# A change to a kernel

A Trainium2 kernel in raw Bass. Each change is traced through the code before it is run; then its result is given, and at the end why.

## The inputs

From the reference program:

~~~python
D_MODEL = 1024
BATCH = 1
SEQ = 1024
DEPTH = 1
DEC_BATCH = 8
DEC_SEQ = 8
PAST_LEN = 2048
PAGE_SIZE = 128
HEAD_DIM = 64
N_HEADS = 8
N_KV_HEADS = 2
ATTN_WIDTH = N_HEADS * HEAD_DIM
KV_WIDTH = N_KV_HEADS * HEAD_DIM
ROPE_DIM = HEAD_DIM // 4
ROPE_THETA = 500000.0
IDX_HEADS = 8
IDX_DIM = 64
TOPK_MAX = 256
QBLK = 128
POOL_WIDTH = D_MODEL - ATTN_WIDTH
POOL_WINDOWS = (2, 4, 8, 16)
POOL_GROUP = POOL_WIDTH // len(POOL_WINDOWS)
POOL_STATE = max(POOL_WINDOWS) - 1
MIX_WIDTH = POOL_WIDTH + ATTN_WIDTH
IN_SPLITS = (POOL_WIDTH, ATTN_WIDTH, KV_WIDTH, KV_WIDTH, IDX_HEADS * IDX_DIM, IDX_DIM, IDX_HEADS)
IN_WIDTH = POOL_WIDTH + ATTN_WIDTH + 2 * KV_WIDTH + IDX_HEADS * IDX_DIM + IDX_DIM + IDX_HEADS
N_GROUPS = 4
EXPERTS_PER_GROUP = 8
N_EXPERTS = N_GROUPS * EXPERTS_PER_GROUP
EXPERT_TOPK = 2
EXPERT_HIDDEN = 256
MOE_BLOCK = 128
NORM_EPS = 1e-6
kernel_name = 'hybrid_pool_dsa_hmoe_step'
_drawn_inputs = setup_inputs
def setup_inputs(seed: int = 0) -> dict:
    key = jax.random.key(seed)
    ks = jax.random.split(key, 24)
    n_pages = PAST_LEN // PAGE_SIZE
    n_pool = (DEC_BATCH * n_pages * 5) // 4
    f32 = jnp.float32
    nrm = lambda k, shape, s: jax.random.normal(k, shape, f32) * s
    page_table = jax.random.permutation(ks[6], n_pool)[:DEC_BATCH * n_pages].reshape(DEC_BATCH, n_pages).astype(jnp.int32)
    return {
        'x_prompt': nrm(ks[0], (BATCH, SEQ, D_MODEL), 1.0),
        'x_sample': nrm(ks[1], (DEC_BATCH, DEC_SEQ, D_MODEL), 1.0),
        'cache_k': nrm(ks[2], (DEPTH, n_pool, PAGE_SIZE, N_KV_HEADS, HEAD_DIM), 1.0),
        'cache_v': nrm(ks[3], (DEPTH, n_pool, PAGE_SIZE, N_KV_HEADS, HEAD_DIM), 1.0),
        'cache_idx_k': nrm(ks[4], (DEPTH, n_pool, PAGE_SIZE, IDX_DIM), 1.0),
        'state_pool': nrm(ks[5], (DEPTH, DEC_BATCH, POOL_STATE, POOL_WIDTH), 1.0),
        'page_table': page_table,
        'norm_mix_g': 1.0 + nrm(ks[7], (DEPTH, D_MODEL), 0.05),
        'w_in': nrm(ks[8], (DEPTH, D_MODEL, IN_WIDTH), D_MODEL ** -0.5),
        'pool_w': nrm(ks[9], (DEPTH, len(POOL_WINDOWS), POOL_GROUP, POOL_GROUP), POOL_GROUP ** -0.5),
        'pool_scale': 1.0 + nrm(ks[10], (DEPTH, POOL_WIDTH), 0.1),
        'w_out': nrm(ks[11], (DEPTH, MIX_WIDTH, D_MODEL), MIX_WIDTH ** -0.5),
        'norm_ffn_g': 1.0 + nrm(ks[12], (DEPTH, D_MODEL), 0.05),
        'router_group_w': nrm(ks[13], (DEPTH, D_MODEL, N_GROUPS), D_MODEL ** -0.5),
        'router_group_b': nrm(ks[14], (DEPTH, N_GROUPS), 0.01),
        'router_expert_w': nrm(ks[15], (DEPTH, D_MODEL, N_EXPERTS), D_MODEL ** -0.5),
        'router_expert_b': nrm(ks[16], (DEPTH, N_EXPERTS), 0.01),
        'expert_w_gate': nrm(ks[17], (DEPTH, N_EXPERTS, D_MODEL, EXPERT_HIDDEN), D_MODEL ** -0.5),
        'expert_w_up': nrm(ks[18], (DEPTH, N_EXPERTS, D_MODEL, EXPERT_HIDDEN), D_MODEL ** -0.5),
        'expert_w_down': nrm(ks[19], (DEPTH, N_EXPERTS, EXPERT_HIDDEN, D_MODEL), EXPERT_HIDDEN ** -0.5),
        'final_norm_g': 1.0 + nrm(ks[20], (D_MODEL,), 0.05),
    }
def setup_inputs(seed=0):
    import zlib
    import numpy as np
    out = dict(_drawn_inputs(seed))
    spreads = {}
    factors = {'router_group_b': 3.865, 'router_expert_b': 3.827}
    for name, (base, spread) in spreads.items():
        noise = np.random.default_rng([zlib.crc32(name.encode()), seed]).standard_normal(out[name].shape)
        drawn = base * np.exp(spread * noise) if base else spread * noise
        out[name] = __import__('jax').numpy.asarray(drawn.astype(out[name].dtype))
    for name, factor in factors.items():
        out[name] = (out[name] * factor).astype(out[name].dtype)
    return out
~~~

## The kernel

This version passes the check below. Parts that the changes do not touch are left out, as marked.

~~~python
from contextlib import ExitStack
import numpy as np
import concourse.bass as bass
from concourse import mybir
F32 = mybir.dt.float32
BF16 = mybir.dt.bfloat16
U32 = mybir.dt.uint32
I32 = mybir.dt.int32
ALU = mybir.AluOpType
ACT = mybir.ActivationFunctionType
AX = mybir.AxisListType
P = 128
D = 1024
KC = D // P
# ... lines 15 to 18 left out
NTOK = SEQ + SR
TILES = NT + 1
PAST, PAGE = 2048, 128
NPG = PAST // PAGE
SLOTS = PAST // P
# ... lines 24 to 34 left out
NE = NG * EPG
HID = 256
CAP = 96
OVB = 2 * NTOK // CAP
OVB += -OVB % 8
NBLK = NE + OVB
# ... lines 41 to 96 left out
def program(nc, x_prompt, x_sample, cache_k, cache_v, cache_idx_k, state_pool, page_table, norm_mix_g, w_in,
# ... lines 98 to 102 left out
    with ctx:
        def sem(name):
            return ctx.enter_context(nc.semaphore(name))
        TOTAL = 53200
        mem = ctx.enter_context(nc.sbuf_tensor("mem", [P, TOTAL], F32))
        ps = ctx.enter_context(nc.psum_tensor("ps", [P, 8, 512], F32))
        at = [0]
        def cut(n, shape=None, dt=F32):
            lo = at[0]
            at[0] += n
            assert at[0] <= TOTAL, at[0]
            v = mem[:, lo:lo + n]
            if dt is not F32:
                v = v.bitcast(dt)
            if shape:
                names = "abcd"[:len(shape)]
                v = v.rearrange(f"p ({' '.join(names)}) -> p {' '.join(names)}", **dict(zip(names, shape)))
            return v
# ... lines 121 to 123 left out
        gb = cut(D)
# ... lines 125 to 135 left out
        sc_at = at[0]
# ... lines 137 to 157 left out
        assert at[0] <= TOTAL - 1024
        at[0] = TOTAL - 1024
        qiT = cut(2 * 512, (2, 4, P))
        kin = [v.rearrange("p (s d) -> p s d", s=SLOTS) for v in (rl[:, :, :].rearrange("p a b -> p (a b)"), mem[:, TOTAL - 1024:TOTAL])]
        at[0] = w1_at
        uB = cut(2 * UT, (2, UT))
        uS = cut(4 * SB * (ST + HALO), (4, SB, ST + HALO))
        sumA = cut(736)
        sumB = cut(736)
        dT = cut(2 * BLK, (2, BLK))
        pw = cut(4 * P, (4, P))
        stt_in = cut(512)
        ut = cut(512)
        uC = cut(4 * SR, (4, SR))
        assert at[0] <= w1_end
        at[0] = mix_at
        xb = cut(3 * D, (3, D))
        assert at[0] <= mask_at_word
        at[0] = persistent
        rt = cut(1400)
        rw = cut(KC * 36, (KC, 36))
        wout = cut(8 * D, (8, D))
        sel_at = at[0]
        SCs = cut(LS)
        sG = cut(LS // 2, None, BF16)
        sT = cut(LS // 2, None, BF16)
        sJ = cut(LS // 2, None, BF16)
        smask = cut(LS // 2, None, BF16)
        region = at[0]
        kiTs = cut(2 * 1024, (2, 8, P))
        rs = cut(2 * HLS, (2, HLS))
        zslots = cut(NBLK * 16, None, I32)
        WD = cut(SB * (P + ST))
        assert at[0] <= TOTAL
        at[0] = region
        Sm = cut(4 * 1024, (2, 2, 1024))
        PT = cut(2 * 1024, (2, 8, P))
        hb = cut(2 * D, (2, D))
        x2 = cut(2 * D, (2, D))
        x2T = cut(D, (KC, P))
        inv_wide = rl[:, 1, :]
        Osb = kiT[:, 0:512]
        mixA = cut(512, (4, P))
        at[0] = region
        mixS = cut(4 * SR, (4, SR))
        Os = cut(P)
        KTs = cut(2 * PAST, (2, PAST))
        Ps = cut(LS)
        PTs = cut((SLOTS + 1) * P, (SLOTS + 1, P))
        last_rows = cut(SLOTS * P)
        gx = cut(NT * (NG + 1))
        gxe = cut(NT * (NG + 1))
        g4 = cut(NT * NG, (NT, NG))
        gpen = cut(NT * NG, (NT, NG))
        gbest, gat, best1, at1, best2, at2, gsum, gdiv = (cut(NT) for _ in range(8))
# ... lines 213 to 218 stand in the diff
        A8 = cut(NT * NE, (NT, NE))
        PRE8 = cut(NT * NE, (NT, NE))
        assert at[0] <= sel_at + LS + 3 * (LS // 2)
        at[0] = at_end
        def row_buffer(lo):
            return mem[:, lo:lo + SLOTS * P].rearrange("p (s d) -> p s d", d=P)
        Kin = [row_buffer(sc_at), row_buffer(sc_at + SLOTS * P), row_buffer(mask_at_word)]
        Vin = [row_buffer(sc_at + 2 * SLOTS * P), row_buffer(sel_at), row_buffer(sel_at + SLOTS * P),
               last_rows.rearrange("p (s d) -> p s d", d=P)]
        Vnew = mem[0:ST, spare_at:spare_at + SB * P].rearrange("t (b n) -> t b n", b=SB)
        assert at[0] <= TOTAL
        at[0] = early
        rows_at = TOTAL - 2 * OSLOTS * D
        wgu, wdn = [], []
        for start, end in ((q_at, mix_at), (mask_at_word, rl_end), (rows_at, rows_at + OSLOTS * D),
                           (rows_at + OSLOTS * D, rows_at + 2 * OSLOTS * D)):
            at[0] = start
            wgu.append(cut(2 * KC * HID, (2, KC, HID)))
            wdn.append(cut(2 * D, (2, D)))
            assert at[0] <= end
        at[0] = persistent + 1400
        xg = cut(2 * D, (2, D))
        xgT = cut(2 * KC * CAP, (2, KC, CAP))
        sg = cut(2 * 2 * CAP, (2, 2 * CAP))
        hT = cut(2 * 2 * CAP, (2, 2, CAP))
        assert at[0] <= TOTAL
        hc = cut(TILES * D, (TILES, D))
        sq = cut(D // 2, None, BF16)
        assert at[0] <= rows_at
        at[0] = rows_at
        o1 = cut(OSLOTS * D, (OSLOTS, D))
        o2 = cut(OSLOTS * D, (OSLOTS, D))
        at[0] = mix_at
        ob = cut(2 * D, (2, D))
        assert at[0] <= mask_at_word
        L8 = con[:, CC["cos"][0]:CC["cos"][0] + NT * 36].rearrange("p (i n) -> p i n", n=36)
        def const(name, rows=P):
            lo, hi = CC[name]
            return con[0:rows, lo:hi]
        def ident(n):
            return con[0:n, CC["ident"][0]:CC["ident"][0] + n]
        def cs(name, i, rows):
            lo = CC[name][0] + i * ROPE
            return con[0:rows, lo:lo + ROPE]
        def rows(i):
            return SR if i == NT else P
        ssq, std, rstd = stat[:, 0:9], stat[:, 9:18], stat[:, 18:27]
        lo_, hi_, mid_, midh_ = (stat[:, 30 + 7 * j:37 + 7 * j] for j in range(4))
        bounds_ = stat[:, 30:44].rearrange("p (a c) -> p a c", a=2)
        cnt_, need_ = stat[:, 219:226], stat[:, 240:247]
        moved_ = stat[:, 226:240].rearrange("p (a c) -> p a c", a=2)
        mx, nb = stat[:, 60:68], stat[:, 68:76]
        esum, einv = stat[:, 76:92], stat[:, 92:108]
        ssq2, std2, rstd2 = stat[:, 108:117], stat[:, 117:126], stat[:, 126:135]
        wsc = stat[:, 135:143]
        pt_i = stat[:, 143:151].bitcast(I32)
        pidx = stat[:, 151:159].bitcast(U32)
        smx, snb, sesum, seinv = (stat[:, 160 + 8 * j:168 + 8 * j] for j in range(4))
        ssq3, std3, rstd3 = stat[:, 192:201], stat[:, 201:210], stat[:, 210:219]
        rt_at = [0]
        def rcut(n, dt=F32):
            rt_at[0] += n
            v = rt[:, rt_at[0] - n:rt_at[0]]
            return v if dt is F32 else v.bitcast(dt)
        bias36 = rcut(36)
        L = rcut(36)
        G8 = rcut(8)
# ... lines 286 to 301 left out
        first = rcut(2 * TILES, U32).rearrange("p (i k) -> p i k", k=2)
# ... lines 303 to 305 left out
        ovb = rcut(OVB + 1, I32)
        ovf = rcut(OVB + 1)
        slot_tok = rcut(NBLK, U32)
# ... lines 309 to 323 left out
        h_dram = nc.dram_tensor("h_rows", (NTOK, D), F32, kind="Internal").ap()
        xn_dram = nc.dram_tensor("xn_rows", (NTOK, D), F32, kind="Internal").ap()
        w_dram = nc.dram_tensor("index_weights", (SR, NH), F32, kind="Internal").ap()
        slot_dram = nc.dram_tensor("slot_tokens", (NBLK * CAP + 2 * NTOK, 16), I32, kind="Internal").ap()
        eo_dram = nc.dram_tensor("expert_rows", (NBLK * CAP, D), F32, kind="Internal").ap()
# ... lines 329 to 332 left out
        SPP = PAGE // SLOTS
# ... lines 334 to 446 left out
        SAME = {"2aACC": "1B4", "2aTR0": "1T0", "2aTR1": "1T1", "2aPS0": "1S0", "2aPS1": "1S1", "2aPS2": "1B5"}
        filled, emptied, use = {}, {}, {}
        for tag, parts, seq in (("1", PART, order), ("2a", P2A, orderA), ("2b", P2B, orderB), ("2c", P2C, orderC)):
            seen = {}
            for q in parts:
                if tag + q in SAME:
                    before = SAME[tag + q]
                    filled[tag + q], emptied[tag + q] = filled[before], emptied[before]
                    seen[q] = use[before[:1]][before[1:]]
                else:
                    filled[tag + q], emptied[tag + q] = sem(f"filled_{tag}_{q}"), sem(f"emptied_{tag}_{q}")
            for q, key in seq:
                use[tag, q, key] = seen.get(q, 0)
                seen[q] = seen.get(q, 0) + 1
            use[tag] = seen
        def claim(pe, tag, q, key):
            if use[tag, q, key]:
                pe.wait_ge(emptied[tag + q], use[tag, q, key])
        def settle(pe, tag):
            for q, n in use[tag].items():
                pe.wait_ge(emptied[tag + q], n)
        def take(eng, tag, q, key):
            eng.wait_ge(filled[tag + q], use[tag, q, key] + 1)
        def copied(eng, tag, q, key):
            eng.wait_ge(emptied[tag + q], use[tag, q, key] + 1)
        consts_in = sem("consts_in")
        small_in = sem("small_in")
        w_in_in = [sem(f"w_in_in{c}") for c in range(4)]
        x_in = [sem(f"x_in{s}") for s in range(3)]
        state_in = sem("state_in")
        dve_step, pool_step = sem("dve_step"), sem("pool_step")
        init_done = sem("init_done")
        ssq_ready, std_ready, rstd_ready, xn_ready = sem("ssq_ready"), sem("std_ready"), sem("rstd_ready"), sem("xn_ready")
        zq_ready = sem("zq_ready")
        z_ready, kv_out, d_ready, u_out, score_added = sem("z_ready"), sem("kv_out"), sem("d_ready"), sem("u_out"), sem("score_added")
        head_select_in = sem("head_select_in")
        phase1 = sem("phase1_done")
        state_out = sem("state_out")
        wscr_out, wsc_in, pt_in = sem("index_weights_out"), sem("index_weights_in"), sem("page_table_in")
        pidx_ready = sem("page_rows_ready")
        ki_in = [sem(f"ki_in{s}") for s in range(2)]
        sample_step = sem("sample_step")
        sec_done, smask_ready = sem("weighted_done"), sem("smask_ready")
        weights_spread = sem("weights_spread")
        phase2a = sem("phase2a_done")
        wout_in, rw_in, gb_in = sem("wout_in"), sem("router_in"), sem("ffn_norm_in")
        s_masked, s_exp, av_done = sem("scores_masked"), sem("probs_ready"), sem("values_summed")
        xr_in, h_out, x2_out = ([sem(f"{n}{s}") for s in range(2)] for n in ("residual_in", "h_out", "x2_out"))
        ssq2_ready, std2_ready, x2_ready, A_ready, ASUM_ready = (
            sem("ssq2_ready"), sem("std2_ready"), sem("x2_ready"), sem("A_ready"), sem("ASUM_ready"))
        logits_split, gexp_ready = sem("logits_split"), sem("gexp_ready")
        prompts_done = sem("prompt_tiles_done")
        K_in, V_in = [sem(f"K_in{s}") for s in range(3)], [sem(f"V_in{s}") for s in range(4)]
        masks_ready = sem("prompt_masks_ready")
        inv_ready, o_kept = sem("inverse_sums_ready"), sem("outputs_kept")
        Vnew_in = sem("Vnew_in")
        smax_ready, sinv_ready = sem("smax_ready"), sem("sinv_ready")
        toki_ready, slots_cleared, dest_ready, slots_out, slots_in = (
            sem("toki_ready"), sem("slots_cleared"), sem("dest_ready"), sem("slots_out"), sem("slots_in"))
        first_ready, ov_slots = sem("first_slots_ready"), sem("overflow_slots")
        phase2 = sem("phase2_done")
        we_in = [sem(f"expert_weights_in{w}") for w in range(WSLOTS)]
        xg_in, eo_out = ([sem(f"{n}{s}") for s in range(2)] for n in ("xg_in", "eo_out"))
        xT_filled, xT_emptied = [sem(f"xT_filled{c}") for c in range(2)], [sem(f"xT_emptied{c}") for c in range(2)]
        gu_filled, hid_ready = sem("gate_up_filled"), sem("hidden_ready")
        silu_ready = sem("silu_ready")
        dn_filled, dn_emptied = [sem(f"down_filled{c}") for c in range(2)], [sem(f"down_emptied{c}") for c in range(2)]
        ov_w, ov_x, ov_pe, ov_act, ov_dve, ov_out = (sem(f"overflow_{n}") for n in ("weights_in", "rows_in", "pe", "act", "dve", "out"))
        experts_done = sem("experts_done")
        o_in = [sem(f"o_in{s}") for s in range(OQ)]
        hc_in, y_ready, y_out = sem("h_and_norm_in"), sem("y_ready"), sem("y_out")
        ysum_ready, ssq3_ready, std3_ready = sem("ysum_ready"), sem("ssq3_ready"), sem("std3_ready")
        prompt_units = [n for n in range(TILES) if UNITS[n] != "S"]
        block = ctx.enter_context(nc.Block())
        def tiles_out(eng, sems, n):
            for s in range(2):
                eng.wait_ge(sems[s], 16 * ((n + 1 - s) // 2))
        def rowsof_dram(ap, i):
            return ap[i * P:i * P + rows(i)]
        def dyn(ap, e):
            return ap[e] if isinstance(e, int) else ap[bass.ds(e, 1)].rearrange("a p c n -> (a p) c n")
        def block_rows(e):
            v = eo_dram.rearrange("(b p) n -> b p n", p=CAP)
            return v[e] if isinstance(e, int) else v[bass.ds(e, 1)].rearrange("a p n -> (a p) n")
        def above(e, n):
            return not isinstance(e, int) or e > n
        def pair(q, u):
            return q * (WSLOTS // 2) + u // 2
        def store_y(eng, i):
            eng.wait_ge(y_ready, i + 1)
            eng.dma_start(rowsof(y_rows, i), hc[0:rows(i), i, :]).then_inc(y_out, 16)
        @block.sync
        def _(sp):
            def rows_in(n):
                sp.dma_start(xb[0:rows(ORDER[n]), n % 3, :], rowsof(x_rows, ORDER[n])).then_inc(x_in[n % 3], 16)
            rows_in(0)
            sp.dma_start(con[:, :], const_table).then_inc(consts_in, 16)
            sp.dma_start(gb[:, :], norm_mix_g[0:1, :].partition_broadcast(P)).then_inc(consts_in, 16)
            sp.dma_start(w1[:, :, 0:CQI - CK], w_in_k[:, :, CK:CQI]).then_inc(w_in_in[0], 16)
            sp.dma_start(w1[:, :, CQI - CK:NKI], w_in_k[:, :, CKI:NIN]).then_inc(w_in_in[0], 16)
            rows_in(1)
            sp.dma_start(w1[:, :, NKI:NIN - CK], w_in_k[:, :, CQI:CKI]).then_inc(w_in_in[1], 16)
            rows_in(2)
            sp.dma_start(SC[0:SR, 0:SB * SR], head_select).then_inc(head_select_in, 16)
            for c in range(SPP):
                sp.dma_start(pt_i[c:P:SPP, :], page_table.rearrange("b j -> j b"),
                             allow_slow_non_contiguous=True).then_inc(pt_in, 16)
            sp.dma_start(psc[:, :], pool_scale[0].rearrange("(g c) -> c g", g=4),
                         allow_slow_non_contiguous=True).then_inc(small_in, 16)
            sp.dma_start(pool_sample[0, :, 0:HALO - ST, :], state_pool[0, :, ST:HALO, :]).then_inc(state_out, 16)
            for n in range(3, TILES):
                take(sp, "1", "T1", ("x", n - 3))
                rows_in(n)
                if n == 3:
                    copied(sp, "1", "B5", ("KV", 0))
                    sp.dma_start(w_dram, W[0:SR, NT, :]).then_inc(wscr_out, 16)
                    sp.wait_ge(wscr_out, 16)
                    for a in range(2):
                        for h in range(NH):
                            sp.dma_start(wsc[a * SR + h * ST:a * SR + (h + 1) * ST, :], w_dram.rearrange("(b t) h -> h t b", t=ST)[h],
                                         allow_slow_non_contiguous=True).then_inc(wsc_in, 16)
                if n == 5:
                    sp.dma_start(w2[:, :, 0:CQ], w_in_k[:, :, 0:CQ]).then_inc(w_in_in[2], 16)
                    sp.dma_start(w2[:, :, CQ:CK], w_in_k[:, :, CQ:CK]).then_inc(w_in_in[3], 16)
            copied(sp, "1", "B4", ("QI", TILES - 1))
            sp.dma_start(pw[:, :, :], pool_w[0].rearrange("g c n -> c g n")).then_inc(small_in, 16)
            sp.dma_start(stt_in[0:SB * HALO, :], state_pool[0].rearrange("b t c -> (b t) c")).then_inc(state_in, 16)
            sp.wait_ge(phase1, 4)
            sp.dma_start(wout[:, 0:4, :], w_out[0, 0:512, :].rearrange("(g c) n -> c g n", c=P)).then_inc(wout_in, 16)
            for g in range(NKV):
                src = w_out[0, 512 + 256 * g:512 + 256 * g + 256, :].rearrange("(h d) n -> d h n", d=HD)
                sp.dma_start(wout[HD * g:HD * g + HD, 4:8, :], src).then_inc(wout_in, 16)
            sp.dma_start(rw[:, :, 0:NG], router_group_w[0].rearrange("(c p) n -> p c n", p=P)).then_inc(rw_in, 16)
            sp.dma_start(rw[:, :, NG:36], router_expert_w[0].rearrange("(c p) n -> p c n", p=P)).then_inc(rw_in, 16)
            sp.dma_start(bias36[:, 0:NG], router_group_b[0:1, :].partition_broadcast(P)).then_inc(rw_in, 16)
            sp.dma_start(bias36[:, NG:36], router_expert_b[0:1, :].partition_broadcast(P)).then_inc(rw_in, 16)
            sp.dma_start(gb[:, :], norm_ffn_g[0:1, :].partition_broadcast(P)).then_inc(gb_in, 16)
            sp.wait_ge(kv_out, 48 * TILES)
            sp.wait_ge(phase2a, 3)
            sp.dma_start(Vnew, v_sample[0].rearrange("b t g d -> t b (g d)")).then_inc(Vnew_in, 16)
            def tail(i):
                s, r = i % 2, rows(i)
                copied(sp, "2b", "M", ("OP", i, 3))
                sp.dma_start(rowsof_dram(h_dram, i), hb[0:r, s, :]).then_inc(h_out[s], 16)
                sp.wait_ge(x2_ready, i + 1)
                sp.dma_start(rowsof_dram(xn_dram, i), x2[0:r, s, :]).then_inc(x2_out[s], 16)
            def residual(i):
                s, r = i % 2, rows(i)
                if 2 <= i:
                    sp.wait_ge(h_out[s], 16 * (i // 2))
                    sp.wait_ge(x2_ready, i - 1)
                sp.dma_start(hb[0:r, s, :], rowsof(x_rows, i)).then_inc(xr_in[s], 16)
            residual(0)
            residual(1)
            for i in range(NT):
                tail(i)
                if i + 2 < NT:
                    residual(i + 2)
            def weights(e, w):
                for half, src in ((0, gate_k), (1, up_k)):
                    sp.dma_start(wgu[w][:, half], dyn(src, e)).then_inc(we_in[w], 16)
                sp.dma_start(wdn[w][:, :, :], dyn(down_k, e)).then_inc(we_in[w], 16)
            sp.wait_ge(prompts_done, 3)
            weights(0, 0)
            copied(sp, "2c", "PV", NPAIR - 1)
            residual(NT)
            weights(1, 1)
            tail(NT)
            sp.wait_ge(phase2, 4)
            for s in range(2):
                sp.wait_ge(xg_in[s], 16)
            weights(2, 2)
            weights(3, 3)
            with sp.Fori(1, NE // WSLOTS) as q:
                for u in range(WSLOTS):
                    sp.wait_ge(dn_filled[1], q * WSLOTS + (u - WSLOTS + 1))
                    weights(q * WSLOTS + u, u)
            tiles_out(sp, h_out, TILES)
            sp.wait_ge(dest_ready, 1)
            for i in range(TILES):
                sp.dma_start(hc[0:rows(i), i, :], rowsof_dram(h_dram, i)).then_inc(hc_in, 16)
            sp.dma_start(gb[:, :], final_norm_g.rearrange("(a n) -> a n", a=1).partition_broadcast(P)).then_inc(hc_in, 16)
            sp.wait_ge(dn_filled[1], NE)
            sp.wait_ge(dest_ready, 1)
            some = sp.value_load(ovb[0:1, OVB:OVB + 1], min_val=0, max_val=OVB)
            with sp.If(some > 0):
                with sp.Fori(0, OVB) as j:
                    sp.wait_ge(ov_pe, j * 3 + 3)
                    e = sp.value_load(ovb[0:1, bass.ds(j, 1)], min_val=0, max_val=NE - 1)
                    sp.dma_start(wgu[0][:, 0], dyn(gate_k, e)).then_inc(ov_w, 16)
                    sp.dma_start(wgu[0][:, 1], dyn(up_k, e)).then_inc(ov_w, 16)
                    sp.dma_start(wdn[0][:, :, :], dyn(down_k, e)).then_inc(ov_w, 16)
                sp.nop()
            with sp.Else():
                sp.nop()
            for i in range(TILES):
                store_y(sp, i)
            sp.wait_ge(y_out, 16 * TILES)
            sp.wait_ge(state_out, 16)
            sp.wait_ge(u_out, 16 * (SB + 1))
        @block.gpsimd
        def _(pool):
            steps = [0]
            def link(ins):
                steps[0] += 1
                ins.then_inc(pool_step, 1)
                pool.wait_ge(pool_step, steps[0])
            pool.memset(QD[:, :, :, :, :], 0.0).then_inc(init_done, 1)
            pool.memset(QB[:, :, :, :, :], 0.0).then_inc(init_done, 1)
            pool.memset(mask[:, 0:3 * P], 0.0).then_inc(init_done, 1)
            pool.wait_ge(consts_in, 32)
            pool.wait_ge(init_done, 3)
# ... lines 659 to 662 left out
            def turn_halves(z, heads, i, r):
                c = cs("cos", i, r).unsqueeze(1).broadcast_to([r, heads, ROPE])
                s = cs("sin", i, r).unsqueeze(1).broadcast_to([r, heads, ROPE])
# ... lines 666 to 712 left out
                    link(pool.tensor_tensor(part(sb_, 3, 15, T), part(sa, 3, 15, T), part(sa, 3, 7, T - 8), ALU.add))
                if n >= 2:
                    take(pool, "1", "T1", ("pool", n - 2))
                if unit == "S":
                    for g, w in enumerate(WINDOWS):
                        link(pool.tensor_scalar(d[:, g], (sa, sb_, sa, sb_)[g][:, g, :, HALO:T], 1.0 / w, None, ALU.mult))
                    pool.tensor_tensor(d, d, u[:, :, :, HALO:T], ALU.subtract).then_inc(d_ready, 1)
                else:
                    g, b = unit
                    src, w = (sa, sb_, sa, sb_)[g], WINDOWS[g]
                    if b == 0:
                        lo = CC["pinv"][0] + 16 * g
                        pool.tensor_tensor(d[:, 0:16], src[:, HALO:HALO + 16], con[:, lo:lo + 16], ALU.mult)
                        link(pool.tensor_scalar(d[:, 16:BLK], src[:, HALO + 16:T], 1.0 / w, None, ALU.mult))
                    else:
                        link(pool.tensor_scalar(d, src[:, HALO:T], 1.0 / w, None, ALU.mult))
                    pool.tensor_tensor(d, d, u[:, HALO:T], ALU.subtract).then_inc(d_ready, 1)
            def index_keys(b):
                if b >= 2:
                    take(pool, "2a", "TR1", b - 2)
                pool.indirect_dma_start(kin[b % 2].rearrange("p s d -> p (s d)"), None, ci_rows,
                                        bass.IndirectOffsetOnAxis(ap=pidx[:, b:b + 1], axis=0)).then_inc(ki_in[b % 2], 16)
            for n in range(TILES):
                rope(n)
                if n == 0:
                    pool.wait_ge(pt_in, 16 * SPP)
                    pool.tensor_scalar(pidx, pt_i, float(SPP), const("pmod")[:, 0:1], ALU.mult, ALU.add).then_inc(pidx_ready, 1)
            for n in range(TILES):
                pooling(n)
                rope_q(n)
                if n == 3:
                    pool.wait_ge(pidx_ready, 1)
                    pool.wait_ge(score_added, n_scores)
                    index_keys(0)
                    index_keys(1)
            for s in range(2):
                pool.wait_ge(ki_in[s], 16)
            copied(pool, "1", "T0", ("q", 0))
            for g in range(NKV):
                q0 = qT[HD * g:HD * (g + 1), :, SEQ:NTOK].rearrange("p h (b t) -> p b h t", b=SB)
                link(pool.tensor_copy(QB[HD * g:HD * (g + 1), :, g, :, :], q0))
            pool.wait_ge(kv_out, 48 * TILES)
            pool.drain().then_inc(phase1, 1)
            pool.wait_ge(phase1, 4)
            link(pool.memset(WD[:, :], 0.0))
            pool.wait_ge(wsc_in, 32 * NH)
            for a in range(2):
                half = slice(a * SR, (a + 1) * SR)
                spread = WD[half, :].rearrange("p (b n) -> p b n", b=SB)[:, :, a * SR:a * SR + ST]
                pool.tensor_tensor(spread, con[half, CC["diag"][0]:CC["diag"][1]].unsqueeze(1).broadcast_to([SR, SB, ST]),
                                   wsc[half, :].unsqueeze(2).broadcast_to([SR, SB, ST]), ALU.mult).then_inc(weights_spread, 1)
                pool.wait_ge(weights_spread, a + 1)
            for b in range(2, SB):
                index_keys(b)
# ... lines 767 to 777 stand in the diff
            def past(buf, src, b, arrived):
                s = b % len(buf)
                pool.indirect_dma_start(buf[s].rearrange("p s d -> p (s d)"), None, src,
                                        bass.IndirectOffsetOnAxis(ap=pidx[:, b:b + 1], axis=0)).then_inc(arrived[s], 16)
            def scatter(i):
                r = rows(i)
                pool.wait_ge(first_ready, i + 1)
                for k in range(2):
                    pool.indirect_dma_start(slot_dram, bass.IndirectOffsetOnAxis(ap=first[0:r, i, k:k + 1], axis=0),
                                            toki[0:r, i, :], None).then_inc(slots_out, 16)
            pool.wait_ge(masks_ready, 1)
            past(Kin, ck_rows, 0, K_in)
# ... lines 790 to 795 stand in the diff
            past(Vin, cv_rows, 1, V_in)
            past(Kin, ck_rows, 2, K_in)
            for p in range(1, NPAIR):
                for b in (2 * p + 1, 2 * p + 2):
                    if b < SB:
                        take(pool, "2c", f"TK{tk_use['k', b - 3, 3]}", ("k", b - 3, 3))
                        past(Kin, ck_rows, b, K_in)
                for b in (2 * p, 2 * p + 1):
                    if p >= 2:
                        take(pool, "2c", "PV", p - 2)
                    past(Vin, cv_rows, b, V_in)
            for i in range(TILES):
                scatter(i)
            pool.wait_ge(slots_out, 16 * 2 * TILES)
            pool.dma_start(slot_tok[0:CAP, 0:NE].bitcast(I32), slot_dram[0:NE * CAP, 0:1].rearrange("(c p) k -> p (c k)", p=CAP),
                           allow_slow_non_contiguous=True).then_inc(slots_in, 16)
            pool.wait_ge(slots_in, 16)
            tiles_out(pool, x2_out, TILES)
            pool.drain().then_inc(phase2, 1)
            pool.wait_ge(phase2, 4)
            for e in range(NE):
                s = e % 2
                if e >= 2:
# ... lines 819 to 824 stand in the diff
            with pool.If(some > 0):
                for i in range(TILES):
                    r = rows(i)
                    for k in range(2):
                        pool.indirect_dma_start(slot_dram, bass.IndirectOffsetOnAxis(ap=dest[0:r, i, k:k + 1], axis=0),
                                                toki[0:r, i, :], None).then_inc(ov_slots, 16)
                pool.wait_ge(ov_slots, 16 * 2 * TILES)
                pool.dma_start(slot_tok[0:CAP, NE:NBLK].bitcast(I32),
                               slot_dram[NE * CAP:NBLK * CAP, 0:1].rearrange("(c p) k -> p (c k)", p=CAP),
                               allow_slow_non_contiguous=True).then_inc(ov_slots, 16)
                pool.wait_ge(ov_slots, 16 * 2 * TILES + 16)
                for j in range(OVB):
                    if j:
                        pool.wait_ge(ov_pe, 3 * j + 3)
                    pool.indirect_dma_start(xg[0:CAP, 0, :], None, xn_dram,
                                            bass.IndirectOffsetOnAxis(ap=slot_tok[0:CAP, NE + j:NE + j + 1], axis=0)).then_inc(ov_x, 16)
                pool.nop()
            with pool.Else():
                pool.nop()
            pool.wait_ge(experts_done, 1)
            for i in range(TILES):
                s, r = i % OSLOTS, rows(i)
                if i >= OQ:
                    pool.wait_ge(o_in[i % OQ], 32 * (i // OQ))
                if i >= OSLOTS:
                    pool.wait_ge(ysum_ready, 2 * (i - OSLOTS + 1))
                for k, o in ((0, o1), (1, o2)):
                    pool.indirect_dma_start(o[0:r, s, :], None, eo_dram,
                                            bass.IndirectOffsetOnAxis(ap=dest[0:r, i, k:k + 1], axis=0)).then_inc(o_in[i % OQ], 16)
        @block.tensor
        def _(pe):
            mm = nc.tensor.matmul
            tr = nc.tensor.transpose
            def x_turn(n):
                r = rows(ORDER[n])
                pe.wait_ge(xn_ready, n + 1)
                for c in range(2):
                    claim(pe, "1", f"T{c}", ("x", n))
                    for j in range(4):
                        ins = tr(ps[:, c, j * P:j * P + r], xb[0:r, n % 3, 4 * c + j:D:KC], ident(r))
                    ins.then_inc(filled[f"1T{c}"], 1)
            def keys_values(n):
                r = rows(ORDER[n])
                tok = slice(ORDER[n] * P, ORDER[n] * P + r)
                for c in range(2):
                    copied(pe, "1", f"T{c}", ("x", n))
                if n == 0:
                    pe.wait_ge(w_in_in[0], 32)
                claim(pe, "1", "B5", ("KV", n))
                for k in range(KC):
                    ins = mm(ps[0:r, 5, 0:NKI], xnT[:, k, tok], w1[:, k, 0:NKI], start=(k == 0), stop=(k == KC - 1))
                ins.then_inc(filled["1B5"], 1)
            def z_turn(n):
                i = ORDER[n]
                r = rows(i)
# ... lines 880 to 1168 left out
            def values(p):
# ... lines 1170 to 1174 left out
                for s in range(SLOTS):
# ... lines 1176 to 1178 left out
                for a in range(2):
                    half = slice(SR * a, SR * (a + 1))
                    ins = mm(ps[half, 7, 0:P], PTs[0:ST, SLOTS, half], Vnew[:, 2 * p + a, :], start=False, stop=True)
# ... lines 1182 to 1218 left out
            def turn_rows(s, c):
                for j in range(4):
                    ins = tr(ps[:, c, j * CAP:(j + 1) * CAP], xg[0:CAP, s, 4 * c + j:D:KC], ident(CAP))
# ... lines 1222 to 1269 left out
            pe.wait_ge(dest_ready, 1)
            some = pe.value_load(ovb[0:1, OVB:OVB + 1], min_val=0, max_val=OVB)
            with pe.If(some > 0):
                pe.nop().then_inc(ov_pe, 3)
                with pe.Fori(0, OVB) as j:
# ... lines 1275 to 1288 left out
        def _(act):
# ... lines 1290 to 1294 left out
            def root(n):
                r = rows(ORDER[n])
                act.wait_ge(ssq_ready, n + 1)
                fn(std[0:r, n:n + 1], ssq[0:r, n:n + 1], ACT.Sqrt, scale=1.0 / D, bias=const("eps", r)).then_inc(std_ready, 1)
# ... lines 1299 to 1343 left out
            def keep_u(n):
# ... lines 1345 to 1357 left out
                else:
                    copy(u[:, 0:HALO], const("z").broadcast_to([P, HALO]))
# ... lines 1360 to 1446 left out
            inorder = SCs[0:SR, 0:PAST].rearrange("r (p s) -> r s p", s=SLOTS)
# ... lines 1448 to 1453 left out
            def tail(t):
                kind, i = t[0], t[1]
                r, s = rows(i), i % 2
                if kind == "SQ":
# ... lines 1458 to 1463 left out
                    fn(std2[0:r, i:i + 1], ssq2[0:r, i:i + 1], ACT.Sqrt, scale=1.0 / D, bias=const("eps", r)).then_inc(std2_ready, 1)
# ... lines 1465 to 1514 left out
            def keep_probs(p):
                for c in range(5):
# ... lines 1517 to 1522 left out
                    else:
                        copy(PTs[0:ST, SLOTS, :], ps[0:ST, 5 + part, 0:P]).then_inc(emptied[f"2cTK{part}"], 1)
# ... lines 1525 to 1590 left out
            act.wait_ge(dest_ready, 1)
            some = act.value_load(ovb[0:1, OVB:OVB + 1], min_val=0, max_val=OVB)
            with act.If(some > 0):
                act.nop().then_inc(ov_out, 16)
                with act.Fori(0, OVB) as j:
# ... lines 1596 to 1599 left out
                act.wait_ge(ov_out, 16 * OVB + 16)
# ... lines 1601 to 1603 left out
            for i in range(TILES):
# ... lines 1605 to 1610 left out
                fn(std3[0:r, i:i + 1], ssq3[0:r, i:i + 1], ACT.Sqrt, scale=1.0 / D, bias=const("eps", r)).then_inc(std3_ready, 1)
        @block.vector
        def _(dve):
            v = nc.vector
            steps = [0]
            def link(ins):
                steps[0] += 1
                ins.then_inc(dve_step, 1)
                dve.wait_ge(dve_step, steps[0])
            def sum_squares(n):
# ... lines 1621 to 1623 left out
                v.tensor_tensor_reduce(out=(junk, selG, selT)[n % 3][0:r, 0:D], in0=x, in1=x, scale=1.0, scalar=0.0, op0=ALU.mult, op1=ALU.add,
# ... lines 1625 to 1660 left out
            def halve(group, c0, step, base):
# ... lines 1662 to 1665 left out
                keep = const("iota", R)[:, 0:2].unsqueeze(2).broadcast_to([R, 2, n])
# ... lines 1667 to 1677 left out
                v.scalar_tensor_tensor(out=moved, in0=cnt.unsqueeze(1).broadcast_to([R, 2, n]), scalar=float(TOPK), in1=keep,
# ... lines 1679 to 1681 left out
                v.copy_predicated(bounds, moved.bitcast(U32), midh.unsqueeze(1).broadcast_to([R, 2, n])).then_inc(step, 1)
# ... lines 1683 to 1711 left out
            def halvings(group, c0, times):
                base, per = steps[0], len(group) + 3
                for it in range(times):
                    run(halve(group, c0, dve_step, base + it * per))
                steps[0] += per * times
# ... lines 1717 to 1721 left out
            def select(group, c0, step, ready):
                per = len(group) + 3
                yield "long"
                yield from bound(group, c0)
                for k in range(ITERS):
                    yield from halve(group, c0, step, k * per)
                yield "short"
                dve.wait_ge(step, ITERS * per)
# ... lines 1730 to 1765 left out
            for k in range(2):
                link(v.tensor_scalar(behind[:, :, k], const("tokid"), float(NBLK * CAP + k * NTOK), None, ALU.add))
# ... lines 1768 to 1772 left out
            def route(i):
# ... lines 1774 to 1785 left out
                pen = oh4[0:r, :].unsqueeze(2).broadcast_to([r, NG, EPG])
# ... lines 1787 to 1803 left out
            def rank(i):
# ... lines 1805 to 1814 left out
                link(v.tensor_scalar(FF[0:r, :], RK[0:r, i, :], float(CAP), float(NBLK * CAP + 2 * NTOK), ALU.is_ge, ALU.mult))
# ... lines 1816 to 1820 left out
            def first_in(scores, best, at_, hot):
                eight = [P, NT, NE]
                link(v.tensor_reduce(best[:, :], scores, AX.X, ALU.max))
                link(v.tensor_tensor(T8[:, :, :], scores, best[:, :].unsqueeze(2).broadcast_to(eight), ALU.is_equal))
                link(v.scalar_tensor_tensor(out=T8[:, :, :], in0=T8[:, :, :], scalar=-float(2 * NE),
                                            in1=const("iota").unsqueeze(1).broadcast_to(eight), op0=ALU.mult, op1=ALU.add))
                link(v.tensor_reduce(at_[:, :], T8[:, :, :], AX.X, ALU.min))
                link(v.tensor_tensor(hot, T8[:, :, :], at_[:, :].unsqueeze(2).broadcast_to(eight), ALU.is_equal))
            def route_prompt():
# ... lines 1830 to 1833 left out
                link(v.tensor_tensor(groups, L8[:, :, 0:NG], gbest[:, :].unsqueeze(2).broadcast_to(four), ALU.subtract))
                link(v.tensor_scalar(g4[:, :, :], groups, 0.0, -float(2 * NE), ALU.is_equal, ALU.mult))
                link(v.tensor_tensor(g4[:, :, :], g4[:, :, :], const("iota")[:, 0:NG].unsqueeze(1).broadcast_to(four), ALU.add))
                link(v.tensor_reduce(gat[:, :], g4[:, :, :], AX.X, ALU.min))
                link(v.tensor_tensor(gpen[:, :, :], g4[:, :, :], gat[:, :].unsqueeze(2).broadcast_to(four), ALU.not_equal))
                link(v.tensor_scalar(gpen[:, :, :], gpen[:, :, :], -BIG, None, ALU.mult))
                for g in range(NG):
                    ins = v.tensor_tensor(E8[:, :, g * EPG:(g + 1) * EPG], L8[:, :, NG + g * EPG:NG + (g + 1) * EPG],
                                          gpen[:, :, g:g + 1].broadcast_to([P, NT, EPG]), ALU.add)
# ... lines 1843 to 1855 left out
            def rank_prompt():
# ... lines 1857 to 1864 left out
                link(v.tensor_scalar(two, RK[:, 0:NT, :], float(CAP), float(NBLK * CAP + 2 * NTOK), ALU.is_ge, ALU.mult))
# ... lines 1866 to 1908 left out
            def by_slot(t):
                return [(smask[0:SR, 0:PAST].rearrange("r (s p) -> r p s", s=SLOTS), t[:, 0:PAST].rearrange("r (p s) -> r p s", s=SLOTS)),
# ... lines 1911 to 1918 left out
            for t in tasks_elsewhere:
# ... lines 1920 to 1933 left out
                elif kind == "V":
                    if t[2] == PAIRS - 1:
# ... lines 1936 to 1940 left out
                        inv = einv[:, e8].rearrange("p (g b) -> p b g", g=NKV).unsqueeze(3).broadcast_to([P, GH, NKV, HD])
# ... lines 1942 to 1981 left out
            link(v.tensor_tensor(wide, cntE[:, :].unsqueeze(2).broadcast_to([P, NE, many]),
                                 ovT[:, 0:many].unsqueeze(1).broadcast_to([P, NE, many]), ALU.is_gt))
# ... lines 1984 to 1990 left out
            link(v.tensor_tensor(wide, const("iota").unsqueeze(1).broadcast_to([P, n, NE]),
                                 efl.unsqueeze(2).broadcast_to([P, n, NE]), ALU.is_equal))
            link(v.tensor_tensor(wide, wide, ovS[:, :].unsqueeze(1).broadcast_to([P, n, NE]), ALU.mult))
# ... lines 1994 to 2001 left out
            wide = sG.bitcast(F32)[:, 0:OVB * NE].rearrange("p (j e) -> p j e", e=NE)
            link(v.tensor_tensor(wide, ovX[:, :].unsqueeze(1).broadcast_to([P, OVB, NE]),
                                 const("iota")[:, 0:OVB].unsqueeze(2).broadcast_to([P, OVB, NE]), ALU.is_le))
            link(v.tensor_reduce(ovf[:, 0:OVB], wide, AX.X, ALU.add))
            link(v.tensor_copy(ovf[:, OVB:OVB + 1], ovX[:, NE - 1:NE]))
            link(v.tensor_scalar(ovf[:, 0:OVB], ovf[:, 0:OVB], float(NE - 1), None, ALU.min))
            v.tensor_copy(ovb[:, :], ovf[:, :]).then_inc(dest_ready, 1)
# ... lines 2009 to 2036 left out
            dve.wait_ge(dest_ready, 1)
            some = dve.value_load(ovb[0:1, OVB:OVB + 1], min_val=0, max_val=OVB)
            with dve.If(some > 0):
                dve.nop().then_inc(ov_dve, 3)
                with dve.Fori(0, OVB) as j:
# ... lines 2042 to 2072 left out
_OUTS = [(1, SEQ, D), (SB, ST, D), (1, 1, SEQ, NKV, HD), (1, 1, SEQ, NKV, HD), (1, 1, SEQ, HD), (1, 1, HALO, 512),
# ... lines 2074 to 2079 left out
    table, spread = constants()
# ... lines 2081 to 2089 left out
~~~

## The check

Each version is built for the chip and then run in the instruction-level simulator with its race detector on. The run must end, and the outputs must be finite and agree with the reference within bounds. A version can fail by a data race, a semaphore race, a deadlock, NaN or inf, wrong values, a read of memory that it has not written, or a refusal by the build. The simulator fills memory that was never written with NaN and refuses most reads of bytes that still belong to an earlier tile.

## Change 1, to the kernel above

~~~diff
--- before.py
+++ after.py
@@ -213,6 +213,7 @@
         E8 = cut(NT * NE, (NT, NE))
         T8 = cut(NT * NE, (NT, NE))
         R8 = cut(NT * NE, (NT, NE))
+        zrow = cut(P)
         at_end = at[0]
         at[0] = sel_at + 2 * SLOTS * P
         OH8 = cut(2 * NT * NE, (2, NT, NE))
@@ -767,11 +768,8 @@
             zero = zslots[:, 0:NBLK * CAP // P * 16]
             link(pool.memset(zslots, 0))
             pool.dma_start(slot_dram[0:NBLK * CAP].rearrange("(p c) k -> p (c k)", p=P), zero).then_inc(slots_cleared, 16)
-            per = OVB * CAP * D // (P * 512)
-            pool.dma_start(eo_dram[NE * CAP:NBLK * CAP, :].rearrange("(p c) n -> p (c n)", p=P).rearrange("p (c n) -> p c n", c=per),
-                           zslots.bitcast(F32)[:, 0:512].unsqueeze(1).broadcast_to([P, per, 512])).then_inc(slots_cleared, 16)
             pool.iota(toki[:, :, :], pattern=[[P, TILES], [0, 16]], base=0, channel_multiplier=1).then_inc(toki_ready, 1)
-            pool.wait_ge(slots_cleared, 32)
+            pool.wait_ge(slots_cleared, 16)
             for s in range(2):
                 pool.wait_ge(ki_in[s], 16 * SB // 2)
             pool.drain().then_inc(phase2a, 1)
@@ -790,6 +788,10 @@
             past(Kin, ck_rows, 1, K_in)
             pool.wait_ge(phase2a, 3)
             past(Vin, cv_rows, 0, V_in)
+            link(pool.memset(zrow, 0.0))
+            per = OVB * CAP * D // (P * P)
+            pool.dma_start(eo_dram[NE * CAP:NBLK * CAP, :].rearrange("(p c) n -> p (c n)", p=P).rearrange("p (c n) -> p c n", c=per),
+                           zrow.unsqueeze(1).broadcast_to([P, per, P])).then_inc(slots_cleared, 16)
             pool.wait_ge(prompts_done, 3)
             tiles_out(pool, h_out, NT)
             tiles_out(pool, x2_out, NT)
@@ -819,6 +821,7 @@
                     pool.wait_ge(xT_filled[1], e - 1)
                 pool.indirect_dma_start(xg[0:CAP, s, :], None, xn_dram,
                                         bass.IndirectOffsetOnAxis(ap=slot_tok[0:CAP, e:e + 1], axis=0)).then_inc(xg_in[s], 16)
+            pool.wait_ge(slots_cleared, 32)
             pool.wait_ge(dn_filled[1], NE)
             pool.wait_ge(dest_ready, 1)
             some = pool.value_load(ovb[0:1, OVB:OVB + 1], min_val=0, max_val=OVB)
~~~

### Trace

1. Hunks in order.
 - Hunk 1 adds `zrow = cut(P)` after `R8`, 128 fp32 words in the overlay that starts at `region`; `at_end` grows by 128.
 - Hunk 2 drops the 2a DMA that zeroed `eo_dram[NE*CAP:]` from `zslots`, and lowers the wait on `slots_cleared` from 32 to 16.
 - Hunk 3, after `past(Vin, cv_rows, 0, V_in)` and before `prompts_done`, adds a Pool memset of `zrow` and a Pool DMA from it to `eo_dram`, with +16 on `slots_cleared`.
 - Hunk 4 waits for `slots_cleared` 32 after the 32 expert gathers are issued.

2. Shapes. NTOK is 1088, so OVB = 2176//96 = 22, rounded up to 24; NBLK = 56. The tail has 24*96 = 2304 rows, 18 per partition, or 18432 words. `per` = 24*96*1024/16384 = 144, and 144*128 = 18432. The source is a stride-0 broadcast, which the Trainium skill's DMA page allows on a source. The shapes agree.

3. Semaphore. Could the wait for 16 be met by the wrong DMA? Only the `slot_dram` clear has been issued then; the new DMA follows in Pool program order. At 32 both have completed in full. Values 16 and 32 are sound.

4. Are the zeros ordered before readers and writers of `eo_dram`'s tail? Overflow `ov_x` gathers and the final `o1`/`o2` gathers stand after `wait_ge(slots_cleared, 32)` on Pool. Overflow blocks need rows from `ov_x`, so their stores should follow too; the storing lines on Activation are left out. The `eo_dram` side raises nothing in print.

5. The memset is under `link`, so `pool_step` is awaited before the DMA reads `zrow`. That write-to-read pair is closed.

6. Which bytes is `zrow`? From `region`: mixS 256, Os 128 (384), KTs 4096 (4480), Ps LS, PTs 17*128 = 2176, last_rows 2048, giving 8704 + LS. Then gx 40, gxe 40, g4 32, gpen 32, eight cuts of 8 = 64, E8, T8, R8 256 each: 976. So `zrow` starts at 9680 + LS.
 LS is defined in a left-out line. `PTs[0:ST, SLOTS, :]` holds the transposed tail after 16 full slots, so a row has PAST + ST = 2056 columns. The assert `sel_at + LS + 3*(LS//2)` needs 5120 <= 2.5*LS, which 2056 meets with 5140. With that, `zrow` is [11736, 11864).

7. Who else owns those words while the memset runs? The 2a overlay is kiTs 2048 + rs about 2056 + zslots 896 + WD 1088 = about 6088, well below. The prompt overlay is Sm 4096, PT 2048 (6144), hb 2048 (8192), x2 2048 (10240), x2T 1024 (11264), mixA 512, so mixA is [11264, 11776). It overlaps `zrow` in [11736, 11776): the last 40 columns of `mixA[:, 3, :]`.

8. Is mixA dead then? It is prompt-tile data, [4, 128 tokens], remade for each tile. The memset comes after `pool.wait_ge(phase2a, 3)` but before `pool.wait_ge(prompts_done, 3)`. The former ends 2a, and 2b runs between the two. The neighbours in the overlay, E8, T8 and R8, also cover mixA words, but their use belongs to routing after the prompt tiles. The waits before the memset are `masks_ready` and `phase2a`; neither says the tiles' copies into mixA or its matmuls have finished. The exact mixA lines are left out, but no printed wait on Pool orders them with the memset or the DMA's read of `zrow`.

9. What would follow besides a race? Zeros might land in mixA, or mixA values might be broadcast into `eo_dram`. Either is schedule dependent; the unordered access itself is there on all schedules.

10. A second lifetime question: who waits for the DMA's read of `zrow` before the words are reused? Expert weight slots 2 and 3 lie in [rows_at, TOTAL). Each needs 4096 + 2048 = 6144 words, so OSLOTS >= 6 and rows_at <= 40912. SP issues `weights(2, 2)` after `phase2` 4; the 32 wait comes later, on Pool only. Whether `zrow` falls there depends on `persistent`, which is not printed. `zrow` is at persistent + 15020 + 11736, so for persistent above about 14156 it does. That would be a second race only if the DMA's read of `zrow` were not known complete by then.

11. Space: 11864 against the former maximum near 11776, inside `assert at[0] <= TOTAL`. The base is unprinted, so a refusal is possible but not shown.

12. Weighing: shapes, semaphore counts and DRAM order hold. The fault is placement: `zrow` shares 40 words per partition with mixA and is written while the prompt tiles run. The race detector is expected to report Pool's memset, or its DMA read, against the accesses to mixA. The forecast is a data race, with the unprinted LS and base the main doubt.

Verdict before the run: it fails with a data race (chance of passing: 14 in 100).

### Result

The version was refused by the build.

~~~text
ValueError: DMA of tensor expert_rows needs 18432 descriptors, 1153 per DMA engine including its semaphore entry when spread over all 16 engines; the Pool's descriptor ring holds 1022 data descriptors plus one semaphore entry per engine, so at most 16352 data descriptors in all. One descriptor moves the last dimension of the access pattern, a run of 128 element(s) of 4 bytes, and the other dimensions repeat it 18432 times in total (access pattern [[128, 18432], [1, 1], [1, 128]]). Split this dma_start into several smaller ones (along the last dimension for a long row, along the first for many rows).
  line 2090, in kernel: program(nc, *args)
  line 648, in program: @block.gpsimd
  line 793, in _: pool.dma_start(eo_dram[NE * CAP:NBLK * CAP, :].rearrange("(p c) n -> p (c n)", p=P).rearrange("p (c n) -> p c n", c=per),
~~~

## Trying a fix

The message refuses the added DMA from `zrow`. `per` is 144, so 128 partitions times 144 runs of 128 words give 18432 descriptors, 1152 per engine plus one for the semaphore, above the ring's 1022 plus one. The removed DMA used 512-word runs, a quarter as many; the change shortened the run without splitting the transfer. A repair on Pool can issue at most 16352 data descriptors in one `dma_start`: two halves of 9216 do, 577 entries per engine each, here with the second issued after the first completes. Step 8 names a further likely fault: `zrow` is written while prompt tiles may use `mixA`. The transfer therefore moves behind `prompts_done`, where the space stays as already built, and its completion is awaited before the `phase2` drain.

~~~diff
--- before.py
+++ after.py
@@ -789,9 +789,13 @@
             pool.wait_ge(phase2a, 3)
             past(Vin, cv_rows, 0, V_in)
+            pool.wait_ge(prompts_done, 3)
             link(pool.memset(zrow, 0.0))
-            per = OVB * CAP * D // (P * P)
-            pool.dma_start(eo_dram[NE * CAP:NBLK * CAP, :].rearrange("(p c) n -> p (c n)", p=P).rearrange("p (c n) -> p c n", c=per),
-                           zrow.unsqueeze(1).broadcast_to([P, per, P])).then_inc(slots_cleared, 16)
-            pool.wait_ge(prompts_done, 3)
+            part_rows = OVB * CAP // 2
+            per = part_rows * D // (P * P)
+            for k in range(2):
+                pool.wait_ge(slots_cleared, 16 + 16 * k)
+                lo = NE * CAP + k * part_rows
+                pool.dma_start(eo_dram[lo:lo + part_rows, :].rearrange("(p c) n -> p (c n)", p=P).rearrange("p (c n) -> p c n", c=per),
+                               zrow.unsqueeze(1).broadcast_to([P, per, P])).then_inc(slots_cleared, 16)
             tiles_out(pool, h_out, NT)
             tiles_out(pool, x2_out, NT)
@@ -814,4 +818,5 @@
             pool.wait_ge(slots_in, 16)
             tiles_out(pool, x2_out, TILES)
+            pool.wait_ge(slots_cleared, 48)
             pool.drain().then_inc(phase2, 1)
             pool.wait_ge(phase2, 4)
@@ -822,5 +827,4 @@
                 pool.indirect_dma_start(xg[0:CAP, s, :], None, xn_dram,
                                         bass.IndirectOffsetOnAxis(ap=slot_tok[0:CAP, e:e + 1], axis=0)).then_inc(xg_in[s], 16)
-            pool.wait_ge(slots_cleared, 32)
             pool.wait_ge(dn_filled[1], NE)
             pool.wait_ge(dest_ready, 1)
~~~

Each half covers 1152 rows, 9 per partition or 72 runs of 128 words, so 9216 descriptors fit. The counts rise 16, 32, 48 in Pool order, and both halves land before `phase2` releases the overlay and before any overflow gather. `prompts_done` should close the clash with `mixA`. The remaining risk is an unprinted use of those words during the sample tile; the space assertions already passed. Chance of passing: 83 in 100.

The patched version passed the check.

The run confirms that the halves fit the ring and that the new order passes; the patched version was not run on a chip. The patch cures the fault, but pauses Pool between the halves, which the limit on one `dma_start` does not ask for, and gives up the overlap with the prompt tiles. The `mixA` clash was a guess at left-out lines. Issuing the transfer on SP, which would first have to wait for the memset, might be another way.

## Why change 1 failed

The Trainium skill's DMA page says that one descriptor moves one contiguous run of the last dimension; its debugging page lists too many descriptors for the Pool queue's carveout, and the message supplies the figure. Before the change `per` was 36 over runs of 512 words: 4608 descriptors, 288 per engine plus one. The longer run protected those lines.

On a chip. The build refuses this version, so no program exists and nothing reaches a chip.

The trace in hindsight. The miss lies in step 2, whose figures hold. It approved the stride-0 source and closed with "The shapes agree". The element count was checked; that one Pool DMA could hold so many runs was assumed, though the same step had both factors of the count. Step 11 considered refusal only for space.

Step 10 also miscounted. From `persistent` to `region` is 1400 + 288 + 8192 + 2056 + 4*1028 = 16048, not 15020; one half-width buffer was lost. With its LS, the threshold for `persistent` is near 13128, not 14156. Step 8 is wrong about `E8`: by the offsets of steps 6 and 7 it is [10968, 11224), which ends before `mixA` starts at 11264; only `T8` and `R8` of the three cover `mixA` words.

Step 12 is wrong that placement is the fault the run would meet: the result was a refusal over descriptors, not the forecast data race. The race of steps 7 and 8 was never tested, since the build stopped first. The patched version keeps the placement of `zrow` but moves its memset behind `prompts_done` and awaits its reads before the `phase2` drain, so its pass neither proves nor refutes it.

To carry over. When a change shortens the last-dimension run of a DMA, enlarges the transfer or moves it to another queue, recount its descriptors as total elements divided by that run, spread over the engines it uses plus one semaphore entry each, and compare that with the descriptor limit of the issuing queue; matching shapes do not show that it fits.
